# A change to a kernel

A Trainium2 kernel in Tile. Each change is traced through the code before it is run; then its result is given, and at the end why.

## The inputs

From the reference program:

~~~python
D_MODEL = 1024
BATCH = 1
SEQ = 512
DEPTH = 2
N_HEADS = 16
HEAD_DIM = D_MODEL // N_HEADS
D_FF = -(-8 * D_MODEL // (3 * 256)) * 256
N_A_LAYERS = DEPTH // 2
N_B_LAYERS = DEPTH - N_A_LAYERS
BLOCK = 128
ROPE_THETA = 10000.0
NORM_EPS = 1e-6
DILATED_BRANCHES = ((128, 1), (512, 4), (2048, 16))
DEPTH_2 = 1
HG_HEADS = 4
HG_KDIM = 128
HG_VDIM = 128
HG_KWIDTH = HG_HEADS * HG_KDIM
HG_WIDTH = HG_HEADS * HG_VDIM
DA_HEADS = 4
DA_HEAD_DIM = 64
DA_WIDTH = DA_HEADS * 2 * DA_HEAD_DIM
MIX_WIDTH = HG_WIDTH + DA_WIDTH
IN_SIZES = (HG_KWIDTH, HG_KWIDTH, HG_WIDTH, HG_WIDTH, DA_WIDTH, DA_WIDTH, DA_WIDTH)
IN_WIDTH = sum(IN_SIZES)
D_FF_2 = -(-8 * D_MODEL // (3 * 256)) * 256
CHUNK = 64
Q_BLOCK = 128
EPS = 1e-6
N_MOD = 6
_drawn_inputs = setup_inputs
def setup_inputs(seed=0):
    out = dict(first_inputs(seed))
    for name, value in second_inputs(seed + 1).items():
        if name != "x":
            out[name + "_2"] = value
    return out
def setup_inputs(seed=0):
    import zlib
    import numpy as np
    out = dict(_drawn_inputs(seed))
    spreads = {}
    factors = {'norm_mix': 3.272,
     'norm_kv': 8.0,
     'norm_ffn': 2.922,
     'norm_final': 2.708,
     'b_ada_2': 4.443,
     'norm1_w_2': 7.539,
     'hgrn_gnorm_w_2': 8.0,
     'diff_lambda_k1_2': 4.634,
     'diff_lambda_q2_2': 64.0,
     'diff_lambda_k2_2': 64.0,
     'diff_subln_w_2': 64.0,
     'norm2_w_2': 8.0,
     'final_norm_w_2': 7.678}
    for name, (base, spread) in spreads.items():
        noise = np.random.default_rng([zlib.crc32(name.encode()), seed]).standard_normal(out[name].shape)
        drawn = base * np.exp(spread * noise) if base else spread * noise
        out[name] = __import__('jax').numpy.asarray(drawn.astype(out[name].dtype))
    for name, factor in factors.items():
        out[name] = (out[name] * factor).astype(out[name].dtype)
    return out
~~~

## The kernel

This version passes the check below. Parts that the changes do not touch are left out, as marked.

~~~python
import math
from contextlib import ExitStack
import numpy as np
import concourse.bass as bass
import concourse.tile as tile
from concourse import mybir
from concourse._compat import with_exitstack
FT = mybir.dt.float32
FR = mybir.dt.float32r
U8 = mybir.dt.uint8
I32 = mybir.dt.int32
AF = mybir.ActivationFunctionType
OP = mybir.AluOpType
P = 128
T = 512
D = 1024
KT = 8
NTB = 4
FF = 2816
NF = FF // P
HALF = NF // 2
EPS = 1e-6
NEG = -(2.0 ** 100)
UNIT = 16
LATE = 2
ORDER_IN = (("f", 0), ("va", 0), ("a", 0), ("f", 1), ("vh", 0), ("a", 1), ("va", 1), ("a", 2), ("f", 2), ("a", 3), ("f", 3),
            ("vh", 1), ("g", 0), ("g", 1), ("g", 2), ("g", 3))
ORDER2 = (4, 5, 0, 1, 6, 2, 7, 3)
LAT = 0.2
RAWBUFS = 2
QKBUFS = 2
VZBUFS = 2
AHEAD = -0.2
POOLK = 2
SLACK = 5.0
FORCE = 3
WARM = 9
VEC = {}
_o = 0
for _n, _w in (("norm_mix0", 8), ("norm_mix1", 8), ("norm_kv", 8), ("norm_ffn0", 8), ("norm_ffn1", 8),
               ("norm_final", 8), ("norm1", 8), ("norm2", 8), ("final", 8), ("c", 8), ("b_ada", 48),
               ("gnorm", 1), ("subln", 1), ("lb", 8), ("lam", 256)):
    VEC[_n] = (_o, _w)
    _o += _w
NVEC = _o
CST = {"tri": 0, "nones": 1, "mask0": 2, "ident": 3}
def weight_plan():
    tiles = []
    gains = {}
    def gain(name, width, i0):
        for hu in range(i0 // 8, len(tiles) // 8):
            gains[hu] = (name, width)
    def form_a(name, m_list, nk=KT, k0=0, c0=0):
        for m in m_list:
            for k in range(nk):
                tiles.append((name, (k0 + k) * P, c0 + m * P))
    def form_b(name, c0):
        for k in range(KT):
            for j in range(4):
                tiles.append((name, k * P, c0 + j * P))
    def pair_k(name, ca, cb):
        wide_k((name, ca), (name, cb))
    def wide_k(*cols):
        for k in range(KT):
            for name, c in cols:
                tiles.append((name, k * P, c))
    def out_proj(name, order):
        for ks in (order[:KT - LATE], order[KT - LATE:]):
            for m in range(KT):
                for k in ks:
                    tiles.append((name, k * P, m * P))
    def ffn(g, u, d, wide=False):
        for half in range(2):
            for f in range(half * HALF, (half + 1) * HALF):
                if wide and f == 0:
                    wide_k((g, 0), (u, 0), (g, P))
                    continue
                if not wide or f != 1:
                    form_a(g, [f])
                form_a(u, [f])
            form_a(d, range(8), nk=HALF, k0=half * HALF)
    for p in range(8):
        if p:
            form_a("w_qkv_a", [p])
            form_a("w_qkv_a", [p], c0=D)
        else:
            pair_k("w_qkv_a", 0, D)
        form_a("w_qkv_a", [p], c0=2 * D)
    out_proj("w_o_a", range(KT))
    ffn("w_gate0", "w_up0", "w_down0")
    while len(tiles) % UNIT:
        tiles.append(None)
    for p in range(8):
        i = len(tiles)
        pair_k("w_kv", p * P, D + p * P)
        gain("norm_kv", 256, i)
        if p % 2 == 0:
            i = len(tiles)
            pair_k("w_q_b", p * P, (p + 1) * P)
            gain("norm_mix1", 256, i)
    out_proj("w_o_b", range(KT))
    ffn("w_gate1", "w_up1", "w_down1")
    for what, h in ORDER_IN:
        if (what, h) == ("f", 0):
            wide_k(("w_in_2", 512), ("w_in_2", 0), ("w_in_2", 2048))
        elif what == "f":
            form_a("w_in_2", [h], c0=512)
            form_a("w_in_2", [h], c0=0)
        elif what == "a":
# ... lines 110 to 120 left out
PLAN, GAINS = weight_plan()
NTILES = len(PLAN)
NUNITS = -(-NTILES // UNIT)
LNEXP = "natural_log_exp_and_others"
SILU = "silu_and_others"
SIGMOID = "sigmoid_and_others"
TABLES = {AF.Exp: LNEXP, AF.Ln: LNEXP, AF.Silu: SILU, AF.Sigmoid: SIGMOID}
class Pool:
    def __init__(self, core, pool):
        self.core, self.pool, self.rings = core, pool, {}
    def tile(self, shape, dtype, name, bufs=1, tag=None):
        t = self.pool.tile(shape, dtype, name=name, tag=tag or name, bufs=bufs)
        ring = self.rings.setdefault(tag or name, [])
        ring.append(t.tensor.name)
        if len(ring) > bufs:
            self.core.inherit(t.tensor.name, ring[-1 - bufs])
        return t
class Core:
    def __init__(self, nc):
        self.nc = nc
        self.pe_t = 0.0
        self.act_t = 0.0
        self.dve_t = 0.0
        self.pool_t = 0.0
        self.dma_t = 0.0
        self.flags = {}
        self.free = list(range(8))
        self.held = []
# ... lines 149 to 151 left out
    def _span(self, ap):
        w = ap.ap[0][0]
        lo = ap.offset % w
        hi = lo + 1 + sum(s * (n - 1) for s, n in tuple(ap.ap)[1:])
        name = ap.tensor.name
        if ap.space == bass.MemoryType.PSUM:
            lo, hi = lo // 512 * 512, -(-hi // 512) * 512
        return name, lo, hi
    def inherit(self, name, old):
        t = [max(w, r) for _, _, w, r, _, _ in self.spans.pop(old, [])]
        if t:
            self.spans[name] = [(0, 1 << 30, 0.0, max(t), None, None)]
    def _ready(self, eng, outs, ins):
        t = 0.0
        for aps, write in ((outs, True), (ins, False)):
            for ap in aps:
                name, lo, hi = self._span(ap)
                psum = ap.space == bass.MemoryType.PSUM
                for a, b, w, r, we, re in self.spans.get(name, ()):
                    if a < hi and lo < b:
                        if we != eng:
                            t = max(t, w)
                        if (write or psum) and re != eng:
                            t = max(t, r)
        return t
    def _done(self, eng, outs, ins, t):
        for aps, write in ((ins, False), (outs, True)):
            for ap in aps:
                name, lo, hi = self._span(ap)
                kept = [e for e in self.spans.get(name, ()) if not (lo <= e[0] and e[1] <= hi and (write or e[4] is None
                                                                     and e[3] < t))]
                if not write:
                    kept = [e for e in kept if not (e[0] == lo and e[1] == hi and e[4] is None and e[5] == eng)]
                kept.append((lo, hi, t, 0.0, eng, None) if write else (lo, hi, 0.0, t, None, eng))
                self.spans[name] = kept
    def _run(self, eng, cost, outs, ins):
        t = max(getattr(self, eng), self._ready(eng, outs, ins)) + cost
        setattr(self, eng, t)
        self._done(eng, outs, ins, t + LAT)
        return t + LAT
    def mm(self, out, lhsT, rhs, start, stop, n=512, group=True):
        self.nc.tensor.matmul(out, lhsT, rhs, start=start, stop=stop, skip_group_check=not group)
        n = max(n, 16)
        cost = max(n / 600.0, 0.213) if rhs.dtype == FT else max(n / 2400.0, 0.105)
        return self._run("pe_t", cost + 0.003, [out], [lhsT, rhs])
    def tr(self, out, in_, ident):
        self.nc.tensor.transpose(out, in_, ident)
        return self._run("pe_t", 0.108, [out], [in_])
    def act(self, out, in_, func, n=512, **kw):
        need = TABLES.get(func)
        if need and need != self.table:
            self.preload(need)
        self.nc.scalar.activation(out, in_, func, **kw)
        aps = [kw[k] for k in ("scale", "bias") if k in kw and not isinstance(kw[k], float)]
        outs = [out] + ([kw["accum_out"]] if "accum_out" in kw else [])
        src = 0.05 if in_.space == bass.MemoryType.PSUM else 0.095
        return self._run("act_t", n / 1200.0 + src + (0.09 if aps else 0.0) + 0.09 * (len(outs) - 1), outs, [in_] + aps)
    def preload(self, name):
        if self.table == name:
            return
        self.table = name
        if name != SIGMOID:
            self.nc.scalar.preload_act_table_set(name)
        self.act_t = max(self.act_t, self.pe_t) + 1.28
    def _dve(self, n, rate, outs, ins):
        return self._run("dve_t", n / rate + 0.065 if n > 16 else 0.2, outs, ins)
    def tt(self, out, a, b, op, n=512):
        self.nc.vector.tensor_tensor(out, a, b, op)
        return self._dve(n, 960.0, [out], [a, b])
    def ptt(self, out, a, b, op, n=512):
        self.nc.gpsimd.tensor_tensor(out, a, b, op)
        return self._run("pool_t", n / 480.0 + 0.1, [out], [a, b])
    def ts(self, out, a, s1, s2, op0, op1=None, n=512, fast=True):
        if op1 is None:
            self.nc.vector.tensor_scalar(out, a, s1, None, op0)
        else:
            self.nc.vector.tensor_scalar(out, a, s1, s2, op0, op1)
        aps = [x for x in (s1, s2) if x is not None and not isinstance(x, (int, float))]
        return self._dve(n + (125 if aps and n > 16 else 0), 1920.0 if fast else 960.0, [out], [a] + aps)
    def stt(self, out, a, s, b, op0, op1, n=512):
        self.nc.vector.scalar_tensor_tensor(out, a, s, b, op0, op1)
        return self._dve(n + (0 if isinstance(s, float) else 58), 960.0, [out],
                         [a, b] + ([] if isinstance(s, float) else [s]))
    def ttr(self, out, a, b, s, first, op0, op1, acc, n=512):
        self.nc.vector.tensor_tensor_reduce(out, a, b, s, first, op0, op1, acc)
        return self._dve(n, 960.0, [out, acc], [a, b])
    def where(self, out, mask, a, n=512):
        self.nc.vector.copy_predicated(out, mask, a)
        return self._dve(n, 960.0, [out], [a, mask, out])
    def recip(self, out, a):
        self.nc.vector.reciprocal(out, a)
        return self._dve(16, 960.0, [out], [a])
    def copy(self, out, a, n=512):
        self.nc.vector.tensor_copy(out, a)
        return self._dve(n, 960.0, [out], [a])
    def dma(self, out, a, kb, sbuf=False):
        self.nc.sync.dma_start(out, a)
        t = max(self.dma_t, self._ready("dma_t", [out], [a] if sbuf else []) + 1.4, self.pe_t + 1.4) + kb / 360.0
        self.dma_t = t
        self._done("dma_t", [out], [a] if sbuf else [], t + 1.6)
        return t + 1.6
    def now(self):
        return self.pe_t + LAT
    def there(self, *aps):
        t = self._ready("pe_t", (), aps)
        if t > self.pe_t:
            yield t
    def clear(self, *aps):
        t = self._ready("pe_t", aps, ())
        while t > self.pe_t:
            yield t
            t = self._ready("pe_t", aps, ())
    def set(self, flag, t=0.0):
        self.flags[flag] = t
    def get(self, *flags):
        for f in flags:
            if f not in self.flags:
                yield f
        t = max(self.flags[f] for f in flags)
        if t > self.pe_t:
            yield t
    def alloc(self, n=1):
        if len(self.free) < n:
            yield lambda: len(self.free) >= n
        got, self.free = self.free[:n], self.free[n:]
        t = max((max(e[2], e[3]) for b in got for e in self.spans.get(self.psum, ()) if e[0] <= b * 512 < e[1]),
                default=0.0)
        if t > self.pe_t:
            yield t
        return got
    def reserve(self, banks):
        self.held = [b for b in banks if b not in self.free]
        self.free = [b for b in self.free if b not in banks]
    def release(self, banks):
        self.free += [b for b in banks if b not in self.held]
        self.held = [b for b in self.held if b not in banks]
    def spawn(self, gen, prio=10):
        th = [prio, len(self.threads), gen, None, 0.0]
        self.threads.append(th)
    def run(self, main):
        self.spawn(main, 1000)
        live = self.threads
        while live:
            ready = []
            for th in live:
                c = th[3]
                if c is None or (c in self.flags if isinstance(c, str) else c()):
                    ready.append(th)
            assert ready, ([(th[0], th[3]) for th in live], self.free)
            now = [th for th in ready if th[4] <= self.pe_t]
            if now:
                th = min(now, key=lambda q: (q[0], q[1]))
            else:
                th = min(ready, key=lambda q: q[4])
                self.pe_t = th[4]
            th[3], th[4] = None, 0.0
            try:
                r = next(th[2])
            except StopIteration:
                live.remove(th)
                continue
            if isinstance(r, (int, float)):
                th[4] = r
            else:
                th[3] = r
@with_exitstack
def kernel_body(ctx: ExitStack, tc, wst, wada, xT, vec, cst, rope, bias1, alibi, hmask, out):
    nc = tc.nc
    E = Core(nc)
    ctx.enter_context(tc.manual_schedule())
    persist = ctx.enter_context(tc.tile_pool(name="persist", bufs=1))
    wpool = Pool(E, ctx.enter_context(tc.tile_pool(name="wpool", bufs=1)))
    tmp = Pool(E, ctx.enter_context(tc.tile_pool(name="tmp", bufs=1)))
    psum = ctx.enter_context(tc.tile_pool(name="psum", bufs=1, space=bass.MemoryType.PSUM))
    ps = psum.tile([P, 8, 512], FT, name="ps")
    E.psum = ps.tensor.name
    h = persist.tile([P, KT, T], FT, name="h")
    xh = persist.tile([P, KT, T], FR, name="xh")
    xl = persist.tile([P, KT, T], FR, name="xl")
    vt = persist.tile([P, NVEC], FT, name="vt")
    cr = persist.tile([P, 4, P], FR, name="cr")
    ones = persist.tile([P, 1], FT, name="ones")
    epst = persist.tile([P, 1], FT, name="eps")
    mod = persist.tile([P, 48], FT, name="mod")
    sc = persist.tile([P, KT], FT, name="sc")
    acc = persist.tile([P, T], FT, name="acc")
    acc2 = persist.tile([P, T], FT, name="acc2")
    rb = persist.tile([P, T], FT, name="rb")
    rc = persist.tile([P, 4, NTB], FT, name="rc")
    gv = persist.tile([P, 64], FT, name="gv")
    def V(name, k=0, n=1):
        o, _ = VEC[name]
        return vt[:, o + k:o + k + n]
    ident = cr[:, CST["ident"], :].bitcast(FT)
    def C(name):
        return cr[:, CST[name], :]
    raw, half_hi, half_lo, highs, lows = {}, {}, {}, {}, {}
    state = {"loaded": 0, "prepped": 0, "i": 0}
    NHALF = -(-NTILES // 8)
    def load_unit():
        u = state["loaded"]
        t = wpool.tile([P, UNIT * P], FT, name="wraw", bufs=RAWBUFS)
        n = min(UNIT, NTILES - u * UNIT) * P
        E.dma(t[:, 0:n], wst[u, :, 0:n], n / 2)
        raw[u] = t
        state["loaded"] += 1
    quiet, by_hand = [], {0, 1}
    def raise_(hu):
        out, a, w, v, op, args = highs[hu].pop(0)
        d = E.act(out, a, AF.Copy, n=w) if v is None else E.act(out, a, AF.Copy, scale=v, n=w)
        lows[hu].append((d, op, args, w))
    def lower(hu):
        _, op, args, w = lows[hu].pop(0)
        op(*args, n=w)
    def finish(hu):
        hs, ls = highs[hu], lows[hu]
        while hs or ls:
            if quiet:
                yield lambda: not quiet
                continue
            th = max(E.act_t - SLACK, E._ready("act_t", [hs[0][0]], [hs[0][1]])) if hs else 1e9
            tl = max(E.dve_t - SLACK, ls[0][0]) if ls else 1e9
            if min(th, tl) > E.pe_t:
                yield min(th, tl)
            elif th <= E.pe_t:
                raise_(hu)
            else:
                lower(hu)
        load_ahead()
    def flush(hu):
        if hu in by_hand:
            return
        while highs.get(hu):
            raise_(hu)
        while lows.get(hu):
            lower(hu)
    def load_ahead():
        while state["loaded"] < NUNITS:
            old = 2 * (state["loaded"] - RAWBUFS)
            if any(x >= state["prepped"] or highs[x] or lows[x] for x in range(max(old, 0), old + 2)):
                break
            load_unit()
    def prep_half(split=1):
        hu = state["prepped"]
        t0 = hu * 8
        u, b = divmod(hu, 2)
        n = min(8, NTILES - t0) * P
        src = raw[u][:, b * 1024:b * 1024 + n]
        hi = wpool.tile([P, 1024], FR, name="whi", bufs=3)
        lo = wpool.tile([P, 1024], FR, name="wlo", bufs=3)
        g = GAINS.get(hu)
        name, w = g or (None, n // split)
        todo, lows[hu] = [], []
        highs[hu] = todo
        for i in range(n // w):
            c = slice(i * w, (i + 1) * w)
            if g:
                v = V(name, PLAN[t0 + i * (w // P)][1] // P)
                todo.append((hi[:, c], src[:, c], w, v, E.stt,
                             (lo[:, c], src[:, c], v, hi[:, c].bitcast(FT), OP.mult, OP.subtract)))
            else:
                todo.append((hi[:, c], src[:, c], w, None, E.tt,
                             (lo[:, c], src[:, c], hi[:, c].bitcast(FT), OP.subtract)))
        E.spawn(finish(hu), 900)
        half_hi[hu], half_lo[hu] = hi, lo
        state["prepped"] += 1
    def wtile(i, n=1, look=2, top=NHALF - 1):
        hu = i // 8
        while state["prepped"] <= min(hu + look, top):
            if state["prepped"] // 2 not in raw:
                for x in range(state["prepped"]):
                    flush(x)
                load_ahead()
            prep_half()
        if highs[hu] or lows[hu]:
            flush(hu)
            load_ahead()
        if i % 8 >= FORCE:
            flush(hu + 1)
        o = (i % 8) * P
        return half_hi[hu][:, o:o + n * P], half_lo[hu][:, o:o + n * P]
    def take(n):
        i = state["i"]
        state["i"] += n
        return i
    def skip_to_unit():
        state["i"] = -(-state["i"] // UNIT) * UNIT
    HALVES = (slice(0, T // 2), slice(T // 2, T))
    FULL = slice(0, T)
    def xs(k):
        return xh[:, k, :], xl[:, k, :]
    def mm3(o, w, x, first, last, n=T):
        E.mm(o, w[0], x[0], first, False, n=n)
        E.mm(o, w[0], x[1], False, False, n=n)
        E.mm(o, w[1], x[0], False, last, n=n)
    def frees(flag):
        return lambda k: E.set(f"{flag}{k}", E.now())
# ... lines 449 to 490 left out
    def split_hi(k, gain=None):
        if gain is None:
            return E.act(xh[:, k, :], h[:, k, :], AF.Copy)
        return E.act(xh[:, k, :], h[:, k, :], AF.Copy, scale=V(gain, k))
    def split_lo(k, gain=None):
        if gain is None:
            return E.tt(xl[:, k, :], h[:, k, :], xh[:, k, :].bitcast(FT), OP.subtract)
        return E.stt(xl[:, k, :], h[:, k, :], V(gain, k), xh[:, k, :].bitcast(FT), OP.mult, OP.subtract)
    def square(a, k, gain=None, c=FULL):
        n = c.stop - c.start
        if k == 0 and a is not None:
            q = a[:, c]
        elif n == T:
            q = tmp.tile([P, T], FT, name="sq", bufs=2)
        else:
            q = tmp.tile([P, n], FT, name="sqh", bufs=4)
        if gain is None:
            return q, E.act(q, h[:, k, c], AF.Square, n=n)
        return q, E.act(q, h[:, k, c], AF.Square, scale=V(gain, k), n=n)
    SPLIT = {"L2": KT - 2, "Z": KT - 2}
# ... lines 511 to 571 left out
    ALL = tuple(range(NTB))
    BLOCKS = ((0, 1), (2, 3))
    def col_sums(src, bank, tbs=ALL, c0=0, first=True, s0=0):
        for tb in tbs:
            E.mm(ps[:, bank, c0 + tb:c0 + tb + 1], src[:, tb * P - s0:(tb + 1) * P - s0], ones, first, True, n=16,
                 group=False)
            first = False
    def newton(dst, y, m, n):
        t = tmp.tile([P, 2, n], FT, name="nw", bufs=4)
        E.stt(t[:, 0], y, -0.5, m, OP.mult, OP.mult, n=4)
        E.tt(t[:, 1], t[:, 0], y, OP.mult, n=4)
        return E.stt(dst, t[:, 1], 1.5, y, OP.add, OP.mult, n=4)
    def rsqrt_cols(dst, m, n=NTB):
        t = tmp.tile([P, 2, n], FT, name="rs", bufs=4)
        yield E.act(t[:, 0], m, AF.Ln, n=4)
        yield E.act(t[:, 1], t[:, 0], AF.Exp, scale=-0.5, n=4)
        yield newton(dst, t[:, 1], m, n)
    def rstd_bank(dst, bank, width, tbs=ALL):
        n = len(tbs)
        src = ps[:, bank, tbs[0]:tbs[0] + n]
        m = tmp.tile([P, n], FT, name="ms", bufs=4)
        t = tmp.tile([P, 2, n], FT, name="rs", bufs=4)
        d = E.act(t[:, 0], src, AF.Ln, scale=1.0 / width, bias=epst, n=4)
        E.ts(m, src, 1.0 / width, EPS, OP.mult, OP.add, n=4)
        yield d
        yield E.act(t[:, 1], t[:, 0], AF.Exp, scale=-0.5, n=4)
        yield newton(dst, t[:, 1], m, n)
    def rstd_cols(dst, src, bank, width, tbs=ALL):
        col_sums(src, bank, tbs)
        yield E.now()
        yield from rstd_bank(dst, bank, width, tbs)
    def bcast(src, bank, tbs=ALL):
        for i, tb in enumerate(tbs):
            E.tr(ps[:, bank, tb * P:(tb + 1) * P], src[:, i:i + 1].to_broadcast([P, P]), ident)
    def norm(tag, cols, banks=None, table=None, gate=None):
# ... lines 607 to 612 left out
        if table:
            preload(table)
        E.set(cols, E.pe_t)
        bcast(rc[:, 0], b[0])
        yield E.now()
# ... lines 618 to 620 left out
    def preload(name=LNEXP):
        E.preload(name)
    KEYS = (((1, 0), (3, 384)), ((2, 0),), ((0, 0),))
    QRYS = (((2, 0), (0, 384)), ((1, 0),), ((3, 0),))
    GW = (512, 256, 512)
    KPOS = {j: (g, c0) for g, bl in enumerate(KEYS) for j, c0 in bl}
    ZB = ((0, 1), (2,), (3, 4))
    ROWS = (slice(0, 64), slice(64, 128))
    def zv(g, hd, c0, c1):
        if g == 1:
            return ps[:, 2, hd * 256 + c0:hd * 256 + c1]
        return ps[:, ZB[g][hd], c0:c1]
    def zview(g):
        if g == 1:
            return ps[:, 2, :].rearrange("p (hd n) -> p hd n", hd=2)
        return ps[:, ZB[g][0]:ZB[g][0] + 2, :]
    def make_pad(pool):
        t = pool.tile([P, 2, P], FR, name="pad")
        nc.gpsimd.memset(t.bitcast(FT), 0.0)
        return t
    def fill_pad(pad, rows):
        for hd in range(2):
            E.act(pad[ROWS[hd], hd, :], rows(hd), AF.Copy, n=P)
    PASSES = ((0, 0), (0, 1), (1, 0))
    def split_two(t, lo, src, scale=1.0):
        for hd in range(2):
            r = ROWS[hd]
            E.act(t[r, hd, :], src[r, :], AF.Copy, scale=scale)
        for hd in range(2):
            r = ROWS[hd]
            a, b = src[r, :], t[r, hd, :].bitcast(FT)
            yield E._ready("dve_t", (), (b,)) - AHEAD
            if src.space == bass.MemoryType.PSUM:
                E.stt(lo(hd), a, scale, b, OP.mult, OP.subtract)
            else:
                E.tt(lo(hd), a, b, OP.subtract)
    def stacked(pool, name, src, bufs=1, scale=1.0):
        t = pool.tile([P, 2, T], FR, name=name + "st", bufs=bufs)
        yield from split_two(t, lambda hd: t[ROWS[1 - hd], hd, :], src, scale)
        return t
    def doubled(pool, name, src, bufs=1, scale=1.0):
        t = pool.tile([P, 2, T], FR, name=name + "hh", bufs=bufs)
        lo = pool.tile([P, T], FR, name=name + "lo", bufs=bufs)
        yield from split_two(t, lambda hd: lo[ROWS[hd], :], src, scale)
        return t, lo
    def double(t):
        for hd in range(2):
            d = E.dma(t[ROWS[1 - hd], hd, :].bitcast(FT), t[ROWS[hd], hd, :].bitcast(FT), 128, sbuf=True)
        return d
    def place(t, src, other):
        for hd in range(2):
            d = E.dma(t[ROWS[hd ^ other], hd, :].bitcast(FT), src[ROWS[hd], :], 128, sbuf=True)
        return d
    def stacked_by_dma(pool, name, src, hi, bufs):
        t = pool.tile([P, 2, T], FR, name=name + "st", bufs=bufs)
        yield E.act(hi.bitcast(FR), src, AF.Copy)
        place(t, hi, 0)
        yield E.tt(src.bitcast(FR), src, hi, OP.subtract)
        return t, place(t, src, 1)
    def doubled_by_dma(pool, name, src, hi, bufs):
        t = pool.tile([P, 2, T], FR, name=name + "hh", bufs=bufs)
        lo = pool.tile([P, T], FR, name=name + "lo", bufs=bufs)
        yield E.act(hi.bitcast(FR), src, AF.Copy)
        place(t, hi, 0)
        d = place(t, hi, 1)
        E.tt(lo, src, hi, OP.subtract)
        return (t, lo), d
    def out_operand(tag, o, flags, xfree, order=tuple(range(KT))):
        def add_k(k):
            yield from E.get(*flags[k], f"{xfree}{k}")
            yield E.act(xh[:, k, :], o[:, k, :], AF.Copy)
            E.set(f"{tag}k{k}", E.tt(xl[:, k, :], o[:, k, :], xh[:, k, :].bitcast(FT), OP.subtract))
        for k in order:
            E.spawn(add_k(k), 5)
    def out_proj(tag, upd, order=tuple(range(KT)), scale=None, halves=None):
        def partial(m, b):
            yield E.now()
            if scale is None:
                E.tt(h[:, m, :], ps[:, b, :], h[:, m, :], OP.add)
            else:
                E.stt(h[:, m, :], ps[:, b, :], scale(m), h[:, m, :], OP.mult, OP.add)
            E.release([b])
# ... lines 703 to 735 left out
    def ffn(tag, pool, explicit, upd, split=False):
        ph = [pool.tile([P, T], FR, name=f"ph{i}") for i in range(HALF)]
        pl = [pool.tile([P, T], FR, name=f"pl{i}") for i in range(HALF)]
        def act_chain(half, f, bg, bu):
            if half:
                yield from E.get(f"{tag}d{f}")
            s = pool.tile([P, T], FT, name="fs", bufs=2)
# ... lines 743 to 745 left out
            else:
                yield from E.get(f"{tag}rb")
                g = pool.tile([P, T], FT, name="fg", bufs=2)
                u = pool.tile([P, T], FT, name="fu", bufs=2)
# ... lines 750 to 780 left out
            if last == KT:
                continue
            i = take((KT - last) * HALF)
            for t in range(2):
                for m in range(last, KT):
                    b = yield from E.alloc()
                    yield from gemm_a(b[0], i + (m - last) * HALF, lambda k: (ph[k], pl[k]), nk=HALF, cols=HALVES[t],
                                      top=NHALF - 1 if t else (i + (KT - last) * HALF - 1) // 8)
                    E.spawn(upd(m, b[0], half, t), 3)
    E.dma(vt[:, 0:KT], vec[:, 0:KT], 4)
    first = wpool.tile([P, UNIT * P], FT, name="wraw", bufs=RAWBUFS)
    for k in range(KT):
        E.dma(h[:, k, :], xT[:, k, :], 256)
        E.dma(first[:, 2 * k * P:2 * (k + 1) * P], wst[0, :, 2 * k * P:2 * (k + 1) * P], 128)
    nc.vector.memset(rb, 0.0)
    idle = rb.bitcast(mybir.dt.bfloat16)
    for _ in range(WARM):
        E.mm(ps[:, 7, :], idle[:, 0:P], idle[:, 0:T], True, True)
    raw[0] = first
    state["loaded"] = 1
    constants = rb.rearrange("p (a b) -> p a b", a=4)
    E.dma(constants, cst, 256)
    load_unit()
    E.dma(vt[:, KT:], vec[:, KT:], 200)
    nc.vector.memset(ones, 1.0)
    nc.vector.memset(epst, EPS)
    preload()
    def evac_v(tag, pool, p, bank, vz, keep=False):
        yield from E.get(f"{tag}0rb")
        f = pool.tile([P, T], FT, name="vT", bufs=2)
        d = E.tt(f, ps[:, bank, :], rb, OP.mult)
        E.release([] if keep else [bank])
        if keep:
            E.set("Az1_-1", d)
        yield d
        if p >= VZBUFS:
            yield from E.get(f"{tag}pv{p - VZBUFS}_0", f"{tag}pv{p - VZBUFS}_1")
        b = yield from E.alloc()
        for j in range(NTB):
            E.tr(ps[:, b[0], j * P:(j + 1) * P], f[:, j * P:(j + 1) * P], ident)
        yield E.now()
        t = vz[p] = pool.tile([P, NTB, 4, 64], FR, name="vz", bufs=VZBUFS)
        z = ps[:, b[0], :].rearrange("p (j hd e) -> p j hd e", j=NTB, hd=2)
        hi = t[:, :, 0:4:3, :]
        yield E.act(hi, z, AF.Copy)
        d = E.tt(t[:, :, 1:3, :], z, hi.bitcast(FT), OP.subtract)
        E.release(b)
        E.set(f"{tag}v{p}", d)
    def pv(tag, pool, p, w, vz, o, hd, own=True):
        def evac(bank):
            yield E.now()
            r, x = slice(hd * 64, hd * 64 + 64), slice(64 - hd * 64, 128 - hd * 64)
            yield E.act(o[r, p, :], ps[x, bank, :], AF.Copy)
            d = E.tt(o[r, p, :], ps[r, bank, :], o[r, p, :], OP.add)
            E.release([bank])
            E.set(f"{tag}o{p}_{hd}", d)
        e = f"_{hd}" if own else ""
        yield from E.get(f"{tag}w0_{p}{e}", f"{tag}v{p}")
        b = yield from E.alloc()
        for x, j in enumerate((1, 3, 2, 0)):
            g, c0 = KPOS[j]
            yield from E.get(f"{tag}w{g}_{p}{e}")
            n = T - P * j
            for y in range(2):
                E.mm(ps[:, b[0], j * P:], vz[p][:, j, 2 * hd:2 * hd + 2, :].rearrange("p x e -> p (x e)"),
                     w[g][y][:, 0 if own else hd, c0:c0 + n], not x and not y, True, n=n, group=False)
        E.set(f"{tag}pv{p}_{hd}", E.now())
        E.spawn(evac(b[0]), 4)
    def attention0(pool):
        o = pool.tile([P, KT, T], FT, name="o")
        vz, pad = {}, make_pad(pool)
        qk = {}
        def evac_qk(p, which, bank, scale, keep=False):
            yield from E.get("A0rb")
            f = pool.tile([P, T], FT, name="qkf", bufs=2)
            d = E.stt(f, ps[:, bank, :], scale, rb, OP.mult, OP.mult)
            E.release([] if keep else [bank])
            if keep:
                E.set("Az2_-1", d)
            yield d
            if p >= QKBUFS:
                yield from E.get(f"Aqk{p - QKBUFS}")
            if which == "k" or p:
                yield from E.get(f"Aq{p}" if which == "k" else f"Ak{p - 1}")
            hi = pool.tile([P, T], FT, name="hin")
            if which == "q":
                qk["q", p], d = yield from doubled_by_dma(pool, "q", f, hi, QKBUFS)
            else:
                qk["k", p], d = yield from stacked_by_dma(pool, "k", f, hi, QKBUFS)
                if p:
                    yield from E.get(f"Aqk{p - 1}")
                fill_pad(pad, lambda hd: hi[ROWS[hd], 2 * P:3 * P])
            E.set(f"A{which}{p}", d)
        def first_hook(k):
            for kk in range(3) if k == 0 else range(k + 2, min(k + 3, KT)):
                hu, left = kk // 4, 3 - kk % 4
                split_hi(kk, "norm_mix0")
                while len(highs[hu]) > left:
                    raise_(hu)
                E.set(f"A0x{kk}", split_lo(kk, "norm_mix0"))
                while len(lows[hu]) + len(highs[hu]) > left:
                    lower(hu)
            if k == KT - 1:
                by_hand.clear()
                E.act(cr, constants, AF.Copy)
            for kk in (k - 1, k)[k == 0:1 + (k == KT - 1)]:
                q, d = square(acc, kk)
                if kk:
                    d = E.tt(acc, acc, q, OP.add)
                E.set(f"A0a{kk}", d)
        def pair(p):
            last = p == 7
            e, sp, w = [None] * 3, [None] * 3, [None] * 3
            z = [zview(g) for g in range(3)]
            def chain(g):
                n = 2 * GW[g]
                if p:
                    yield from E.get(f"Ae{g}_{p - 1}")
                t = e[g] = pool.tile([P, 2, GW[g]], FT, name=f"e{g}")
                yield E.ts(t.bitcast(I32), z[g].bitcast(I32), 0x7FFFFFFF, None, OP.bitwise_and, n=n, fast=False)
                yield E.act(t, t, AF.Exp, scale=-1.0, n=n)
                yield E.act(t, t, AF.Ln, bias=1.0, n=n)
                yield E.stt(t, z[g], 0.0, t, OP.max, OP.add, n=n)
                if p:
                    yield from E.get(f"Asp{g}_{p - 1}")
                hi = pool.tile([P, 2, GW[g]], FR, name=f"sph{g}")
                lo = pool.tile([P, 2, GW[g]], FR, name=f"spl{g}")
                sp[g] = (hi, lo)
                yield E.act(hi, t, AF.Copy, n=n)
                E.set(f"As{g}_{p}", E.tt(lo, t, hi.bitcast(FT), OP.subtract, n=n))
            def weights(g):
                n = 2 * GW[g]
                yield E.now()
                d = E.act(e[g], z[g], AF.Exp, n=n)
                E.set(f"Az{g}_{p}", d)
                if last:
                    E.release(ZB[g])
                yield d
                if p:
                    yield from E.get(f"Apv{p - 1}_0", f"Apv{p - 1}_1")
                hi = pool.tile([P, 2, GW[g]], FR, name=("wh0", "wh1", "sph2")[g])
                lo = pool.tile([P, 2, GW[g]], FR, name=("wl0", "wl1", "spl2")[g])
                w[g] = (hi, lo)
                yield E.act(hi, e[g], AF.Copy, n=n)
                d = E.tt(lo, e[g], hi.bitcast(FT), OP.subtract, n=n)
                E.set(f"Ae{g}_{p}")
                E.set(f"Aw{g}_{p}", d)
            def suffix(j):
                g, c0 = KPOS[j]
                for hd in range(2 - (g == 1)):
                    for j2 in range(3, j - 1, -1):
                        g2, c2 = KPOS[j2]
                        n = T - P * j2
                        for i in range(2):
                            st = C("tri") if j2 == j else C("nones")
                            if g == 1:
                                E.mm(z[1][:, :, P * (j2 - j):], st, sp[g2][i][:, :, c2:c2 + n], False, True, n=2 * n,
                                     group=False)
                            else:
                                E.mm(zv(g, hd, c0 + P * (j2 - j), c0 + T - P * j), st, sp[g2][i][:, hd, c2:c2 + n],
                                     False, True, n=n, group=False)
            yield from E.get(f"Aq{p}", f"Ak{p}")
            (qh, ql), kk = qk["q", p], qk["k", p]
            for g, blocks in enumerate(KEYS):
                yield from E.get(f"Az{g}_{p - 1}")
                for low in range(2):
# ... lines 947 to 988 left out
        for p in range(8):
            if p == 0:
# ... lines 991 to 994 left out
                E.spawn(pair(p), 10 + p)
            for which, scale in (("q", 0.125), ("k", 1.0))[:2 * (p > 0)]:
                if p >= QKBUFS:
                    yield from E.get(f"Aqk{p - QKBUFS}")
                early = (p, which) == (1, "q")
                b = (3,) if early else (yield from E.alloc())
                yield from gemm_a(b[0], take(KT))
                E.spawn(evac_qk(p, which, b[0], scale, early), 4)
                if which == "k":
                    E.spawn(pair(p), 10 + p)
            if p >= 2:
# ... lines 1006 to 1010 left out
    def ada(pool):
        tiles = []
        def load():
            i = len(tiles)
            if i < 6 * KT:
                wt = pool.tile([P, D], FT, name="adaw", bufs=4)
                E.dma(wt, wada[i // KT, i % KT], 512)
                tiles.append(wt)
        yield from E.get("F0rb")
        for _ in range(3):
            load()
        yield E.pe_t + 15.0
        yield E.act(sc, V("c", 0, KT), AF.Silu, n=8)
        for j in range(6):
            a = pool.tile([P, D], FT, name="adacc")
            for k in range(KT):
# ... lines 1027 to 1031 left out
                load()
                yield max(E.pe_t + 4.0, d)
            hi = pool.tile([P, D], FR, name="adah")
            yield E.act(hi, a, AF.Copy, n=D)
            lo = pool.tile([P, D], FR, name="adal")
# ... lines 1037 to 1042 left out
            row = pool.tile([1, D], FT, name="adar", bufs=2)
# ... lines 1044 to 1046 left out
            r8 = pool.tile([KT, P], FT, name="ada8", bufs=2)
            yield E.dma(r8, row, 4, sbuf=True)
            b = yield from E.alloc()
            E.tr(ps[:, b[0], 0:KT], r8, ident[0:KT, 0:KT])
# ... lines 1051 to 1055 left out
    def softmax_rows(s, g, z, bias, mx, den, flag, heads=(0, 1)):
# ... lines 1057 to 1059 left out
        for i, c0 in QRYS[g]:
            n = P * (i + 1)
            for x, hd in enumerate(heads):
                d = E.ttr(s[:, x, c0:c0 + n], z(hd, c0, c0 + n), bias[:, T - n:], 1.0, 2 * NEG, OP.add,
                          OP.max, mx[:, c:c + 1], n=n)
                c += 1
            yield E.dve_t - AHEAD
        E.set(flag)
        cs = slice(x0, c)
        yield E.ts(mx[:, cs], mx[:, cs], -1.0, None, OP.mult, n=4)
        c = x0
        for i, c0 in QRYS[g]:
            n = P * (i + 1)
            for x in range(nh):
                a = s[:, x, c0:c0 + n]
                d = E.act(a, a, AF.Exp, bias=mx[:, c:c + 1], accum_out=den[:, c:c + 1], n=n)
                c += 1
            yield E.act_t - AHEAD
        yield d
        yield E.recip(den[:, cs], den[:, cs])
    def attention1(pool):
        o = pool.tile([P, KT, T], FT, name="o")
        vz, pad = {}, make_pad(pool)
        bias = pool.tile([P, T], FT, name="bias")
        rp = pool.tile([P, 2, T], FT, name="rp")
# ... lines 1085 to 1087 left out
        def evac_qk(p, which, bank, scale, x):
            yield from E.get("Brope")
            if x >= 2:
                yield from E.get(f"Bf{x - 2}")
            f = pool.tile([P, T], FT, name="rf", bufs=2)
            fs = pool.tile([P, T], FT, name="rfs", bufs=2)
            t1 = pool.tile([P, T], FT, name="rt", bufs=2)
            d = E.act(f, ps[:, bank, :], AF.Copy)
            for q4 in range(4):
                s4 = q4 ^ 1
                d = E.dma(fs[q4 * 32:(q4 + 1) * 32, :], f[s4 * 32:(s4 + 1) * 32, :], 64, sbuf=True)
            E.stt(t1, ps[:, bank, :], scale, rp[:, 0, :], OP.mult, OP.mult)
            E.release([bank])
            yield d
            yield E.stt(fs, fs, scale, rp[:, 1, :], OP.mult, OP.mult)
            yield E.tt(t1, t1, fs, OP.add)
            if p >= 2:
                yield from E.get(f"Bqk{p - 2}_0", f"Bqk{p - 2}_1")
            if which == "k":
                qk["k", p], d = yield from doubled_by_dma(pool, "k", t1, f, 2)
            else:
                qk["q", p], d = yield from stacked_by_dma(pool, "q", t1, f, 2)
                if p:
                    yield from E.get(f"Bqk{p - 1}_0", f"Bqk{p - 1}_1")
                fill_pad(pad, lambda hd: f[ROWS[hd], P:2 * P])
            E.set(f"Bf{x}")
            E.set(f"B{which}{p}", d)
        def rope_scale():
            yield from E.get("B0rb")
            for i in range(2):
                d = E.tt(rp[:, i, :], rp[:, i, :], rb, OP.mult)
            E.set("Brope", d)
        def head(p, hd):
            r = slice(hd * 64, hd * 64 + 64)
            md = pool.tile([P, 2, 4], FT, name=f"md{hd}", bufs=2)
            mx, den = md[:, 0, :], md[:, 1, :]
            s, w = [None] * 3, [None] * 3
            def rows(g):
                s[g] = pool.tile([P, 1, GW[g]], FT, name=f"s{g}{hd}")
# ... lines 1127 to 1138 left out
            def weights(g):
# ... lines 1140 to 1144 left out
                hi = pool.tile([P, 1, n], FR, name=f"wh{g}{hd}")
                lo = pool.tile([P, 1, n], FR, name=f"wl{g}{hd}")
# ... lines 1147 to 1186 left out
        def pair(p):
            for hd in range(2):
                E.spawn(head(p, hd), 10 + 2 * p + hd)
# ... lines 1190 to 1221 left out
    def explicit_x(bank, gain, shift, tag, t):
        c = HALVES[t]
        n = T // 2
        for k in range(KT):
            u = tmp.tile([P, n], FT, name="ut", bufs=3)
# ... lines 1227 to 1236 left out
    def mod_col(j):
        return lambda k: mod[:, j * 8 + k:j * 8 + k + 1]
    ga, gb = gv[:, 0:8], gv[:, 8:16]
    def modulation():
        yield from E.get("mod")
        for g, j, names in ((ga, 8, ("norm1", "norm_final")), (gb, 32, ("norm2",))):
            E.ts(g, mod[:, j:j + 8], 1.0, None, OP.add, n=8)
            for n in names:
                d = E.tt(g, g, V(n, 0, 8), OP.mult, n=8)
        E.set("mods", d)
    def norm_in(t):
# ... lines 1248 to 1259 left out
        m = tmp.tile([P, 2, 2], FT, name="mi", bufs=4)
        e = tmp.tile([P, 2], FT, name="me", bufs=4)
# ... lines 1262 to 1264 left out
        rr = tmp.tile([P, 2, 2], FT, name="ri", bufs=4)
        yield from rsqrt_cols(rr.rearrange("p a b -> p (a b)"), m.rearrange("p a b -> p (a b)"))
        bcast(rr[:, 1, :], b[1], tbs)
        E.tt(rc[:, 0, r], rr[:, 0, :], rr[:, 0, :], OP.max, n=4)
        yield E.now()
        yield from explicit_x(b[1], lambda k: ga[:, k:k + 1], mod_col(0), "L2", t)
        E.release(b)
        E.set(f"L2n{t}")
    def residual_in():
        yield from E.get("L2n0", "L2n1")
        b = yield from E.alloc()
        bcast(rc[:, 0], b[0])
        yield E.now()
        yield E.act(rb, ps[:, b[0], :], AF.Copy)
        E.release(b)
        for k in range(KT):
            E.stt(h[:, k, :], h[:, k, :], V("norm_final", k), rb, OP.mult, OP.mult)
            yield E.dve_t + 1.0
        E.set("L2h", E.dve_t)
    def norm_half(tag, t, bank):
        tbs = BLOCKS[t]
# ... lines 1286 to 1304 left out
        r = tmp.tile([P, 2], FT, name="rh", bufs=4)
# ... lines 1306 to 1310 left out
    def norm_mid(tag, t, gain, shift):
        b = []
        yield from norm_half(tag, t, b)
        yield from explicit_x(b[1], gain, shift, tag, t)
        if t:
            preload(SILU)
        E.release(b)
    def head_norm(pool, bank, width, gain, dst):
        yield E.now()
        q = pool.tile([P, T], FT, name="hsq", bufs=2)
        E.act(q, ps[:, bank, :], AF.Square)
        yield E.act(dst, ps[:, bank, :], AF.Copy)
        c = tmp.tile([P, NTB], FT, name="hc", bufs=4)
        yield from rstd_cols(c, q, bank, width)
        bcast(c, bank)
        yield E.now()
        yield E.stt(dst, dst, gain, ps[:, bank, :], OP.mult, OP.mult)
    def layer2(pool):
        o = pool.tile([P, KT, T], FT, name="o")
        vh = pool.tile([P, NTB, 512], FT, name="vh")
        va = pool.tile([P, NTB, 512], FT, name="va")
        hm = pool.tile([P, 7, P], U8, name="hm")
        hmf = pool.tile([P, 7, P], FT, name="hmf", tag="at", bufs=2)
# ... lines 1334 to 1336 left out
        def setup():
# ... lines 1338 to 1340 left out
            l0, l1 = V("lb", 0, 4), V("lb", 4, 4)
            E.tt(t[:, 0:4], l0, l1, OP.max, n=4)
            E.tt(t[:, 4:8], l0, t[:, 0:4], OP.subtract, n=4)
            E.tt(t[:, 8:12], l1, t[:, 0:4], OP.subtract, n=4)
            lp = pool.tile([P, T], FT, name="lp", tag="hsq", bufs=2)[:, 0:P].rearrange("p (a b) -> p a b", a=2)
# ... lines 1346 to 1357 left out
        def evac_f(hd, bank):
            yield from E.get("Csetup")
            if hd >= 2:
                yield from E.get(f"Chgo{hd - 2}")
            f = pool.tile([P, T], FT, name="hf", bufs=2)
            k = pool.tile([P, T], FT, name="hk", bufs=2)
            fq[hd] = [f, k]
            yield E.act(f, ps[:, bank, :], AF.Sigmoid)
            E.release([bank])
            yield E.ts(f, f, om[:, hd:hd + 1], lb[:, hd:hd + 1], OP.mult, OP.add)
            E.set(f"Cf{hd}", E.ts(k, f, -1.0, 1.0, OP.mult, OP.add))
        def evac_q(hd, bank):
            if hd >= 2:
                yield from E.get(f"Chgo{hd - 2}")
            q = pool.tile([P, T], FT, name="hq", bufs=2)
            fq["q", hd] = q
            E.set(f"Chq{hd}", E.act(q, ps[:, bank, :], AF.Copy))
            E.release([bank])
        def evac_a(hd, which, bank):
            if hd >= 1:
                yield from E.get(f"Cqk{hd - 1}")
            if which == "q":
                qk["q", hd] = yield from stacked(pool, "q", ps[:, bank, :], scale=0.125)
                d = E.dve_t + LAT
            else:
                qk["k", hd] = yield from doubled(pool, "k", ps[:, bank, :])
                d = double(qk["k", hd][0])
            E.release([bank])
            E.set(f"C{which}{hd}", d)
        def evac_g(hd, bank):
            yield from E.get(f"Chgo{hd}")
            sg = pool.tile([P, T], FT, name="sg", tag="hf", bufs=2)
            yield E.act(sg, ps[:, bank, :], AF.Silu)
            E.release([bank])
            E.set(f"Co{hd}", E.tt(o[:, hd, :], o[:, hd, :], sg, OP.mult))
# ... lines 1393 to 1405 left out
            def evac():
                yield E.now()
                for y in range(2):
                    d = E.act(dst[:, 2 * y:2 * y + 2, half * 256:half * 256 + 256],
                              ps[:, b[y], :].rearrange("p (a b) -> p a b", a=2), AF.Copy)
                    E.release([b[y]])
                    yield d
                E.set(f"{flag}{half}", d)
            E.spawn(evac(), 4)
        def one(evac, *args, **kw):
            b = yield from E.alloc()
            yield from gemm_a(b[0], take(KT), **kw)
            E.spawn(evac(*args, b[0]), 4)
        def hgrn(heads):
            for hd in heads:
# ... lines 1421 to 1423 left out
                at = pool.tile([P, 10, P], FT, name="at", bufs=2)
                a4 = at[:, 0:4, :]
                def blocks(b):
                    for t4 in range(4):
                        c = slice(t4 * P, (t4 + 1) * P)
                        E.mm(ps[:, b, c], k[:, c], q[:, c], True, True, n=P)
# ... lines 1430 to 1480 left out
                E.release(b)
                E.set(f"Chgo{hd}", E.dve_t)
        AB = (0, 2, 0)
        TB = (0, 2, 1)
        biases = []
        def load_bias(hd):
            biases.append(pool.tile([P, T], FT, name="al", bufs=2))
            E.dma(biases[-1], alibi[hd], 256)
        def attn():
            yield lambda: not E.held
            load_bias(0)
            for hd in range(4):
# ... lines 1493 to 1496 left out
                avh = pool.tile([P, NTB, P], FR, name="avh")
                avl = pool.tile([P, NTB, P], FR, name="avl")
# ... lines 1499 to 1503 left out
                mx = pool.tile([P, 8], FT, name="mx")
                den = pool.tile([P, 8], FT, name="den")
                s, w = [None] * 3, [None] * 3
                def rows(g):
                    s[g] = pool.tile([P, 2, GW[g]], FT, name=f"s{g}")
# ... lines 1509 to 1522 left out
                def weights(g):
                    n = GW[g]
                    yield E.now()
                    z = ps[:, TB[g], 0:n]
                    hi = pool.tile([P, n], FR, name=f"wh{g}")
                    lo = pool.tile([P, n], FR, name=f"wl{g}")
                    w[g] = (hi, lo)
                    yield E.act(hi, z, AF.Copy, n=n)
                    E.set(f"Cw{g}_{hd}", E.tt(lo, z, hi.bitcast(FT), OP.subtract, n=n))
# ... lines 1532 to 1562 left out
                yield from head_norm(pool, 3, P, sub, o[:, 4 + hd, :])
                E.set(f"Co{4 + hd}", E.dve_t)
            E.release(range(4))
        E.spawn(setup(), 8)
# ... lines 1567 to 1591 left out
    def scaled(t):
        c = HALVES[t]
        for k in range(KT):
            if k < KT - 1:
                yield from E.get(f"Za{k}" + (f"_{t}" if k > SPLIT["Z"] - 1 else ""))
            else:
                yield from E.get(f"Zq_{t}")
            yield E.act_t - SLACK
            d = E.act(h[:, k, c], h[:, k, c], AF.Copy, scale=V("final", k), n=T // 2)
            E.set(f"Zs{k}_{t}", d)
    def final(t):
        c = HALVES[t]
        b = []
        E.spawn(scaled(t), 3)
        yield from norm_half("Z", t, b)
        for k in range(KT):
            yield from E.get(f"Zs{k}_{t}")
            d = E.tt(h[:, k, c], ps[:, b[1], c], h[:, k, c], OP.mult, n=T // 2)
            if k % 2:
                E.dma(out[:, k - 1:k + 1, c], h[:, k - 1:k + 1, c], 256, sbuf=True)
            yield d
    def down(nxt, **kw):
        def upd(m, b, half, t=None):
            return update(m, b, nxt if half else None, scale=kw.get("scale"), x=kw.get("x", True),
                          gain2=kw.get("gain2"), t=t)
        return upd
    def main():
        with tc.tile_pool(name="attn0", bufs=1) as pool:
            pool = Pool(E, pool)
            yield from attention0(pool)
        with tc.tile_pool(name="ffn0", bufs=1) as pool:
# ... lines 1623 to 1629 left out
        with tc.tile_pool(name="attn1", bufs=1) as pool:
            pool = Pool(E, pool)
            yield from attention1(pool)
        with tc.tile_pool(name="ffn1", bufs=1) as pool:
# ... lines 1634 to 1639 left out
        with tc.tile_pool(name="layer2", bufs=1) as pool:
# ... lines 1641 to 1644 left out
        with tc.tile_pool(name="ffn2", bufs=1) as pool:
# ... lines 1646 to 1650 left out
def _cols(a):
    return np.ascontiguousarray(a.reshape(-1, P).T)
# ... lines 1653 to 1702 left out
_ORDER = ("wst", "wada", "xT", "vec", "cst", "rope", "bias1", "alibi", "hmask")
def kernel(**inputs):
# ... lines 1705 to 1708 left out
    args = [nc.dram_tensor(n, arrays[n].shape, mybir.dt.from_np(arrays[n].dtype), kind="ExternalInput").ap()
            for n in _ORDER]
    out = nc.dram_tensor("out", (P, KT, T), FT, kind="ExternalOutput").ap()
# ... lines 1712 to 1717 left out
~~~

## The check

Each version is built for the chip and then run in the instruction-level simulator with its race detector on. The run must end, and the outputs must be finite and agree with the reference within bounds. A version can fail by a data race, a semaphore race, a deadlock, NaN or inf, wrong values, a read of memory that it has not written, or a refusal by the build. The simulator fills memory that was never written with NaN and refuses most reads of bytes that still belong to an earlier tile. Tile gives a tile its slot at its first write; tiles of one tag take their slots in the order in which the code first writes them, while other ready work may be reordered; a deadlock over slots is found when the kernel is built.

## Change 1, to the kernel above

~~~diff
--- before.py
+++ after.py
@@ -27,12 +27,14 @@
             ("vh", 1), ("g", 0), ("g", 1), ("g", 2), ("g", 3))
 ORDER2 = (4, 5, 0, 1, 6, 2, 7, 3)
 LAT = 0.2
+DMALAT = 1.2
 RAWBUFS = 2
 QKBUFS = 2
 VZBUFS = 2
-AHEAD = -0.2
+AHEAD = 0.0
 POOLK = 2
 SLACK = 5.0
+SLACKD = 1.0
 FORCE = 3
 WARM = 9
 VEC = {}
@@ -246,10 +248,10 @@
         return self._dve(n, 960.0, [out], [a])
     def dma(self, out, a, kb, sbuf=False):
         self.nc.sync.dma_start(out, a)
-        t = max(self.dma_t, self._ready("dma_t", [out], [a] if sbuf else []) + 1.4, self.pe_t + 1.4) + kb / 360.0
+        t = max(self.dma_t, self._ready("dma_t", [out], [a] if sbuf else []) + 1.4, self.pe_t + 1.4) + max(kb / 360.0, 0.65 if sbuf else 0.5)
         self.dma_t = t
-        self._done("dma_t", [out], [a] if sbuf else [], t + 1.6)
-        return t + 1.6
+        self._done("dma_t", [out], [a] if sbuf else [], t + DMALAT)
+        return t + DMALAT
     def now(self):
         return self.pe_t + LAT
     def there(self, *aps):
@@ -370,7 +372,7 @@
                 yield lambda: not quiet
                 continue
             th = max(E.act_t - SLACK, E._ready("act_t", [hs[0][0]], [hs[0][1]])) if hs else 1e9
-            tl = max(E.dve_t - SLACK, ls[0][0]) if ls else 1e9
+            tl = max(E.dve_t - SLACKD, ls[0][0]) if ls else 1e9
             if min(th, tl) > E.pe_t:
                 yield min(th, tl)
             elif th <= E.pe_t:
~~~

### Trace

1. The diff, hunk by hunk.
 - Constants: `DMALAT = 1.2` and `SLACKD = 1.0` are new module names; `AHEAD` goes from -0.2 to 0.0.
 - `Core.dma`: the modelled duration gets a floor of 0.65 or 0.5, and the modelled latency goes from 1.6 to `DMALAT`. The `dma_start` line is untouched.
 - `finish`: the threshold for `lower` uses `SLACKD`. It concerns `lows`, the tags `wraw`, `whi`, `wlo`, and the DVE stream.
 No shape, bank, tag, bufs count or operand is altered.

2. What can the numbers reach? `pe_t`, `act_t`, `dve_t` and `dma_t` are Python floats used by `run` to choose the next generator. With `tc.manual_schedule()` they decide the order in which instructions are written. Dependencies on bytes are still tracked by Tile from that order. The danger is therefore a generator that relied on a time, not a flag, before writing or recycling a buffer.

3. Names. `DMALAT` is read in `dma` and `SLACKD` in `finish`; both are module globals defined before any call. `max(kb / 360.0, 0.65 if sbuf else 0.5)` parses as a two-argument max. With kb=128 and `sbuf` true it gives 0.65; with kb=512, 1.42.

4. Can `finish` starve with a smaller slack? `tl = max(E.dve_t - SLACKD, ls[0][0])`; if above `pe_t` it yields that number. `run` either lets another thread advance, or sets `self.pe_t = th[4]`. When the thread resumes with `dve_t` grown it yields again, which is bounded by other threads' work. If only it remains, `pe_t` reaches `dve_t - 1` and `lower` runs.

5. Lows now linger longer. Can a matmul read `wlo` before it is written? `wtile` has `if highs[hu] or lows[hu]: flush(hu)`, and flush empties both lists before the slices return. The exception is `if hu in by_hand: return` for halves 0 and 1. There `first_hook` does the work: for kk=0, left=3; kk=2, left=1; kk=3, left=0, in hu 0; kk=4 restarts with left=3 in hu 1. If `finish` took items earlier, `while len(lows[hu]) + len(highs[hu]) > left` merely runs less. After the first loop highs is at most left, so a total above left implies a nonempty lows and `pop(0)` is legal. The hook forces by count, not time; the gemm calling it is left out and is not altered.

6. Can `wraw` be overwritten under a pending lower? `load_ahead` breaks when `highs[x] or lows[x]` for the two halves of unit loaded-2. For loaded=2, halves 0 and 1; for loaded=10, halves 16 and 17; for the last unit, the same form. Late lowers delay the load only. If `state["prepped"] // 2 not in raw`, `wtile` flushes every earlier half and then loads, so `raw[u]` exists. During the first halves, flush skips 0 and 1; a need for unit 2 means half 4, and with look=2 that comes at hu=2, beyond the by-hand tiles 0-15; the hook at k=7 clears `by_hand`.

7. `whi`/`wlo` with bufs=3: at hu, halves up to hu+2 are prepared, so half hu+2 recycles hu-1. Its lowers still read `whi` of hu-1, but those were flushed when hu-1 was used. The order holds by index.

8. AHEAD: `yield E._ready("dve_t", (), (b,)) - AHEAD` now resumes 0.2 sooner. The hi half was written by `E.act` before the yield in the same generator, so the later `E.stt` reads written bytes. In `softmax_rows` the yields after `ttr` and `act` are likewise followed by code using `mx` and `den` already written in order.

9. Changed DMA times: do flags move before their writes? `double`, `place` return times, and `E.set(f"A{which}{p}", d)` runs after `dma_start` was written. The Trainium skill's DMA page says that only the completion semaphore orders a dependent access; Tile makes that wait from the tracked accesses, not from `d`.

10. Rings under a shifted interleave. `hin` (one buffer) is gated by `Aq{p}` for k and `Ak{p-1}` for q. `qkf` has two buffers: q(p+1) recycles q(p). The main generator takes `Aqk{p-1}` before that gemm, and the pair needs `Ak{p-1}`, so q(p) has no flag left outstanding; only short time yields at priority 4 remain, against a whole gemm at 1000. In attention1, `rf`, `rfs` and `rt` are gated by `Bf{x-2}`. `adaw` loads one tile per tile used. `vT`, `md` and `fg` depend partly on left-out lines.

11. PSUM banks: `alloc` takes from a list filled by `release`, which follows the last written reader. `evac_v` with `keep` hands over through `Az1_-1`. Timing alters which bank number is given, not ownership; the fixed banks sit behind `reserve`.

12. Weighing: no fault found. The riskiest access is the later lower into `wlo` against its matmul, closed by `if highs[hu] or lows[hu]: flush(hu)`. What remains is a short-lived ring, such as `qkf`, whose safety partly leans on modelled time, where a changed interleave could give a slot deadlock. The forecast is a pass.

Verdict before the run: it passes the check (chance of passing: 84 in 100).

### Result

The version deadlocked.

~~~text
DeadlockException: Deadlock detected!
Tile wraw_387 (needed by I-388, InstDMACopy from kernel.py::250) is waiting for a slot of tag 'wraw' (without tag= or offset=, a tile's tag is its name) of pool 'wpool' (bufs=2); all of that tag's slots are held by wraw_260, wraw_313.
Tile qkf_377 (needed by I-378, InstTensorScalarPtr from kernel.py::234) is waiting for a slot of tag 'qkf' (without tag= or offset=, a tile's tag is its name) of pool 'attn0' (bufs=2); all of that tag's slots are held by qkf_301, qkf_347.
If the tiles on a line above must be live at the same time, raise bufs= for their tag or give some of them another tag.
  line 1714, in kernel: with tile.TileContext(nc) as tc:
~~~

## Trying a fix

Step 10 checked this ring but not its start. I-378, the `stt` at line 234, needs `qkf_377`; `qkf_301` and `qkf_347` hold both slots. The main generator takes `Aqk{p - QKBUFS}` only from p=2, so at p=1 nothing makes an evacuation wait for pair 0's tiles. The spacing of the numbers likely makes the three k0, q1 and k1. k0 first waits for `Aq0`, whose modelled time comes after q0's four copies. The new floor turns each from 128/360 = 0.36 into 0.65, four from 1.42 to 2.6, more than the 0.4 that `DMALAT` saves. So k0's subtraction or its last `place` is written too late, behind the blocked DVE or behind I-388 on the sync queue. I-388 waits for readers of `wraw_260`, likely lowers behind I-378. The repair must order each refill after the last use written for its slot: `A{which}{p - 1}` marks it. `vT` has no such gate inside `evac_v` either; it is given `{tag}v{p - 2}`.

~~~diff
--- before.py
+++ after.py
@@ -810,4 +810,6 @@
     def evac_v(tag, pool, p, bank, vz, keep=False):
         yield from E.get(f"{tag}0rb")
+        if p >= 2:
+            yield from E.get(f"{tag}v{p - 2}")
         f = pool.tile([P, T], FT, name="vT", bufs=2)
         d = E.tt(f, ps[:, bank, :], rb, OP.mult)
@@ -855,4 +857,6 @@
         def evac_qk(p, which, bank, scale, keep=False):
             yield from E.get("A0rb")
+            if p:
+                yield from E.get(f"A{which}{p - 1}")
             f = pool.tile([P, T], FT, name="qkf", bufs=2)
             d = E.stt(f, ps[:, bank, :], scale, rb, OP.mult, OP.mult)
~~~

q(p) now follows every written use of q(p-1)'s `qkf`, and k(p) those of k(p-1), so two slots suffice. The new risk is a PSUM bank held while a flag is awaited. For p of 2 or more the main generator already took `Aqk{p - 2}`, so the earlier q and k chains need no further bank; at p=1 they need none. Left-out rings under the shifted order may still hide a second deadlock. Chance of passing: 77 in 100.

The patched version passed the check.

The pass bears out that the printed gates remove the slot deadlock; the patched version was not run on a chip. Which evacuations the three `qkf` names are stays a guess, as does the link to the lowers of `wraw_260`. No single line of change 1 was reverted, so the blame on the floor is untested, and so is the `vT` gate alone. The calls of `evac_v` and the start of pair 0 stand in left-out lines, so that `vT` has no other gate cannot be read from the printed code. The patch cures the order and keeps the whole change. It adds slightly more order than needed: `E.get` also waits for the flag's modelled copy time, and `Ak` comes after `fill_pad`, so a bank can be held longer.

## Why change 1 failed

The deciding rule is the message's slot rule together with the code's write order. A tile's first write waits until a slot is released by the last use of the tile in it, and if that use is written behind the waiting instruction on the same in-order queue, or behind a second queue that waits in turn, neither can move. `E.get("A0rb")` orders nothing between pairs. Before the change, only modelled timing kept the last uses of the first `qkf` tiles ahead of the refills.

On a chip. The build stops while the instructions are being ordered, so no program exists and nothing reaches a chip.

The trace in hindsight. Step 10 went wrong over `qkf`. Its "The main generator takes `Aqk{p-1}` before that gemm" is true of q(p+1) only from q2 on: the code has `if p >= QKBUFS: yield from E.get(f"Aqk{p - QKBUFS}")` with `QKBUFS = 2`, so neither gemm of pair 1 waits for such a flag. For q1, `b = (3,) if early` also skips `alloc`.

Inside `evac_qk` the gates `Aq{p}` and `Ak{p - 1}` come after the tile and its `stt`, so they protect `hin`, not `qkf`. Running p = 0 and 1 by hand would have shown four `qkf` tiles, for two slots, able to pass `A0rb` with no printed flag between them to order the refills. The step also followed only the q tiles, though k(p+1) takes its tile from the same ring and k0 keeps its own while it waits for `Aq0`.

The step then closed on "a whole gemm at 1000" against priority 4, although a thread sleeping until a modelled time does not compete by priority. Step 12 named `qkf` and slot deadlock as the residue, yet kept the pass.

Step 6 asked only about overwriting `wraw` and never whether its load could wait behind a stuck VectorE queue.

To carry over. When modelled latencies or slacks that decide written order change, list for each small ring the flag that is awaited before the tile's first write. A gate placed after that write does not protect the ring. One that starts at p = 2 is early enough where two slots take one tile per pair, but here they take two, so it leaves pair 1 to timing.
